# A change to a kernel

A Trainium2 kernel in Tile for eight cores. Each change is traced through the code before it is run; then its result is given, and at the end why.

## The inputs

From the reference program:

~~~python
D_MODEL = 2048
BATCH = 1
SEQ = 256
DEPTH = 1
CHUNK = 64
Q_BLOCK = 128
POOL_WINDOWS = (2, 4, 8, 16)
POOL_GROUPS = 4
POOL_WIDTH = D_MODEL // 2
POOL_GROUP_DIM = POOL_WIDTH // POOL_GROUPS
N_HEADS = 8
HEAD_DIM = D_MODEL // 32
V_DIM = 2 * HEAD_DIM
QK_WIDTH = N_HEADS * 2 * HEAD_DIM
ATTN_WIDTH = N_HEADS * V_DIM
N_BRANCHES = 2
IN_COLS = POOL_WIDTH + 2 * QK_WIDTH + ATTN_WIDTH + N_BRANCHES * D_MODEL
NUM_BUCKETS = 32
MAX_DISTANCE = 128
PEER_HEADS = 8
N_KEYS = 128
N_EXPERTS = N_KEYS * N_KEYS
PEER_KEY_DIM = 256
PEER_HALF = PEER_KEY_DIM // 2
PEER_TOPK = 16
PEER_TOKEN_BLOCK = 128
PLE_DIM = 256
ALPHA = (2 * DEPTH) ** 0.25
BETA = (8 * DEPTH) ** -0.25
LN_EPS = 1e-5
MASK_VALUE = -1e30
kernel_name = "hybrid_pool_diffattn_peer_deepnorm"
_drawn_inputs = setup_float32
def setup_float32(seed: int = 0) -> dict:
    key = jax.random.key(0)
    ks = jax.random.split(key, 32)
    f32 = jnp.float32
    nrm = lambda k, shape, s: jax.random.normal(k, shape, f32) * s
    L, D = DEPTH, D_MODEL
    return {
        "x": nrm(ks[0], (BATCH, SEQ, D), 1.0),
        "p": nrm(ks[1], (DEPTH, BATCH, SEQ, PLE_DIM), 1.0),
        "ln_in_g": 1.0 + nrm(ks[2], (D,), 0.02),
        "ln_in_b": nrm(ks[3], (D,), 0.02),
        "w_in": nrm(ks[4], (L, D, IN_COLS), D ** -0.5),
        "pool_grp_w": nrm(ks[5], (L, POOL_GROUPS, POOL_GROUP_DIM, POOL_GROUP_DIM), POOL_GROUP_DIM ** -0.5),
        "pool_scale": 1.0 + nrm(ks[6], (L, POOL_WIDTH), 0.1),
        "lambda_q1": nrm(ks[7], (L, HEAD_DIM), 0.1),
        "lambda_k1": nrm(ks[8], (L, HEAD_DIM), 0.1),
        "lambda_q2": nrm(ks[9], (L, HEAD_DIM), 0.1),
        "lambda_k2": nrm(ks[10], (L, HEAD_DIM), 0.1),
        "subln_g": 1.0 + nrm(ks[11], (L, V_DIM), 0.02),
        "w_branch_pool": nrm(ks[12], (L, POOL_WIDTH, D), POOL_WIDTH ** -0.5 * BETA),
        "w_branch_attn": nrm(ks[13], (L, ATTN_WIDTH, D), ATTN_WIDTH ** -0.5 * BETA),
        "gate_b": nrm(ks[14], (L, N_BRANCHES, D), 0.1),
        "w_out": nrm(ks[15], (L, D, D), D ** -0.5 * BETA),
        "ln1_g": 1.0 + nrm(ks[16], (L, D), 0.02),
        "ln1_b": nrm(ks[17], (L, D), 0.02),
        "peer_wq": nrm(ks[18], (L, D, PEER_HEADS * PEER_KEY_DIM), D ** -0.5),
        "peer_keys1": nrm(ks[19], (L, N_KEYS, PEER_HALF), PEER_HALF ** -0.5),
        "peer_keys2": nrm(ks[20], (L, N_KEYS, PEER_HALF), PEER_HALF ** -0.5),
        "peer_u": nrm(ks[21], (L, N_EXPERTS, D), D ** -0.5),
        "peer_v": nrm(ks[22], (L, N_EXPERTS, D), BETA),
        "ple_w": nrm(ks[23], (L, PLE_DIM, D), PLE_DIM ** -0.5 * BETA),
        "ple_gate_w": nrm(ks[24], (L, D, D), D ** -0.5),
        "ln2_g": 1.0 + nrm(ks[25], (L, D), 0.02),
        "ln2_b": nrm(ks[26], (L, D), 0.02),
        "rel_bias": nrm(ks[27], (NUM_BUCKETS, N_HEADS), 0.5),
    }
def setup_float32(seed=0):
    import zlib
    import numpy as np
    out = dict(_drawn_inputs(seed))
    spreads = {}
    factors = {'lambda_k1': 187.576,
     'lambda_q2': 5.488,
     'lambda_k2': 8.0,
     'subln_g': 4.167,
     'ln2_g': 20.352,
     'ln2_b': 21.593,
     'lambda_q1': 27.642}
    for name, (base, spread) in spreads.items():
        noise = np.random.default_rng([zlib.crc32(name.encode()), seed]).standard_normal(out[name].shape)
        drawn = base * np.exp(spread * noise) if base else spread * noise
        out[name] = __import__('jax').numpy.asarray(drawn.astype(out[name].dtype))
    for name, factor in factors.items():
        out[name] = (out[name] * factor).astype(out[name].dtype)
    return out
def setup_inputs():
    return {k: jnp.asarray(v).astype(jnp.bfloat16) for k, v in setup_float32(0).items()}
~~~

## The kernel

This version passes the check below. Parts that the changes do not touch are left out, as marked.

~~~python
import numpy as np
import concourse.bass as bass
from concourse import mybir
BF = mybir.dt.bfloat16
F32 = mybir.dt.float32
U32 = mybir.dt.uint32
OP = mybir.AluOpType
ACT = mybir.ActivationFunctionType
AX = mybir.AxisListType
ALPHA = 2.0 ** 0.25
DEPTH = 4
YP = ((0, 6), (6, 12), (12, 16))
FP = ((0, 6), (6, 10), (10, 14), (14, 16))
EPS = 1e-5
ALL8 = ("core_a", "core_b", "hbm")
BUCKET_STARTS = [0, 1, 2, 3, 4, 5, 6, 7, 8, 12, 16, 23, 32, 46, 64, 91]
WINDOWS = (2, 4, 8, 16)
def input_shard_spec():
    return {
        "w_branch_pool": (None, None, ALL8),
        "w_branch_attn": (None, None, ALL8),
        "gate_b": (None, None, ALL8),
# ... lines 23 to 30 left out
def _constants():
    import ml_dtypes
    bf = ml_dtypes.bfloat16
    ident = np.eye(128, dtype=np.float32)
    flip = ident[:, ::-1]
    iota = np.tile(np.arange(128, dtype=np.float32)[None, :], (128, 1))
# ... lines 37 to 49 left out
def kernel(tc, ins, outs):
# ... lines 51 to 54 left out
    pool_d = nc.inline_tensor(pool_np, name="c_pool")
    pid = nc.sync.partition_id()
    K = 1024
    with (
# ... lines 59 to 61 left out
        tc.psum_pool(name="ptr", bufs=2) as ptr,
        tc.psum_pool(name="psm", bufs=2) as psm,
        tc.tile_pool(name="dram", bufs=1, space=bass.MemoryType.DRAM) as dram,
    ):
        def at(kb, shape, dt, name):
            return big.tile(shape, dt, name=name, offset=int(kb * K))
        def acc():
            return pacc.tile([128, 512], F32, name="acc")
        def tr():
            return ptr.tile([128, 1024], BF, name="tr")
        def sm():
            return psm.tile([128, 512], F32, name="sm")
        queue = []
        def load(out, in_):
            d = nc.sync.dma_start(out=out, in_=in_)
            if len(queue) >= DEPTH:
                tc.add_manual_dep(
                    d.ins, queue[-DEPTH].ins.name,
                    mybir.DependencyInfo(mybir.DependencyClass.Sync, mybir.DependencyReason.DATA),
                    reason="bounded load queue",
                )
            queue.append(d)
        uT = at(0, [128, 16, 2048], BF, "uT")
        win = at(64, [128, 16, 1024], BF, "win")
        xt = at(96, [128, 2, 2048], BF, "xt")
        xh = at(104, [128, 2, 2048], BF, "xh")
        xnT = at(178, [128, 16, 256], BF, "xnT")
# ... lines 89 to 91 left out
        wbp = at(96, [128, 8, 256], BF, "wbp")
        wba = at(100, [128, 8, 256], BF, "wba")
        wout = at(104, [128, 2, 2048], BF, "wout")
        grpw = at(190, [128, 8, 256], BF, "grpw")
        ident = small.tile([128, 384], BF, name="ident")
        idt = ident[:, 0:128]
        flip = ident[:, 128:256]
        iota = ident[:, 256:384]
        Pm = at(120, [128, 2, 256], BF, "Pm")
        xs = ins["x"]
# ... lines 102 to 104 left out
                    xt[:, t, hf * 1024:(hf + 1) * 1024],
                    xs[0, t * 128:(t + 1) * 128, hf * 1024:(hf + 1) * 1024],
                )
        xo = at(194, [32, 2048], BF, "xo")
        nc.scalar.dma_start(out=xo[:], in_=xs[0, bass.ds(nc.scalar.partition_id() * 32, 32), :])
        nc.scalar.dma_start(out=ident[:], in_=misc_d[:, :])
        rows = at(198, [128, 128], BF, "rows")
        nc.vector.memset(rows[:], 0.0)
        for i, nm in enumerate(("ln_in_g", "ln_in_b", "ln1_g", "ln1_b", "ln2_g", "ln2_b")):
# ... lines 114 to 124 left out
        for i, nm in enumerate(("lambda_q1", "lambda_k1", "lambda_q2", "lambda_k2")):
# ... lines 126 to 128 left out
        rb = small.tile([32, 1], BF, name="rb")
        nc.scalar.dma_start(out=rb[:], in_=ins["rel_bias"][:, :], allow_slow_non_contiguous=True)
        w3 = ins["w_in"][0, :, :].rearrange("(c p) n -> p c n", p=128)
        for c0 in range(0, 16, 8):
            for dst, src in ((0, 0), (128, 3072), (256, 1024), (384, 2048)):
                load(win[:, c0:c0 + 8, dst:dst + 128], w3[:, c0:c0 + 8, bass.ds(pid * 128 + src, 128)])
        eps_c = small.tile([128, 1], F32, name="eps_c")
        nc.gpsimd.memset(eps_c[:], EPS)
        mhalf = small.tile([128, 1], F32, name="mhalf")
        nc.gpsimd.memset(mhalf[:], -0.5)
        ones_f = small.tile([128, 128], F32, name="ones_f")
# ... lines 140 to 142 left out
        cols = small.tile([128, 128], F32, name="cols")
# ... lines 144 to 146 left out
        g2 = cols[:, 64:80]
        hgb = small.tile([128, 4], F32, name="hgb")
        nc.vector.tensor_scalar(hgb[:], cols[:, 104:108], 0.5, None, OP.mult)
        subg = small.tile([128, 1], F32, name="subg")
# ... lines 151 to 154 left out
        lsum = small.tile([128, 2], F32, name="lsum")
        nc.vector.reduce_sum(lsum[:], lprod[:], AX.X)
        lexp = small.tile([128, 2], F32, name="lexp")
        nc.scalar.activation(lexp[:], lsum[:], ACT.Exp)
        nlam = small.tile([128, 1], F32, name="nlam")
# ... lines 160 to 166 left out
        bv_d = dram.tile([512], BF, name="bv_d")
# ... lines 168 to 176 left out
        mv = small.tile([128, 2, 2], F32, name="mv")
        rstd = small.tile([128, 2], F32, name="rstd")
# ... lines 179 to 185 left out
        for t in range(2):
            ve = small.tile([128, 1], F32, name=f"ve{t}")
# ... lines 188 to 209 left out
                        xnT[:, k, :], tp[:, c * 256:(c + 1) * 256], ACT.Identity,
                        bias=b_in[:, k:k + 1], scale=g_in[:, k:k + 1],
                    )
        identf = small.tile([32, 32], F32, name="identf")
        nc.gpsimd.tensor_copy(identf[:], ident[0:32, 0:32])
        agb = small.tile([128, 32], F32, name="agb")
        nc.vector.tensor_scalar(agb[:], cols[:, 0:32], ALPHA, None, OP.mult)
        xoh = at(112, [32, 2048], F32, "xoh")
        so = small.tile([32, 8], F32, name="so")
# ... lines 219 to 228 left out
        xno = at(202, [128, 16, 32], F32, "xno")
# ... lines 230 to 235 left out
            xno[:], xo_p[:].rearrange("p (k t) -> p k t", k=16), agb[:, 0:16].unsqueeze(2).to_broadcast([128, 16, 32]), OP.mult
        )
        nc.vector.tensor_tensor(xno[:], xno[:], agb[:, 16:32].unsqueeze(2).to_broadcast([128, 16, 32]), OP.add)
        nc.scalar.dma_start(
            out=Pm[:], in_=pool_d[bass.ds(nc.scalar.partition_id(), 1), :, :].rearrange("o (t p) n -> p (o t) n", p=128)
        )
        for dst, src in ((512, 4096), (768, 6144)):
            for c0 in range(0, 16, 8):
                load(win[:, c0:c0 + 8, dst:dst + 256], w3[:, c0:c0 + 8, bass.ds(pid * 256 + src, 256)])
        u3 = ins["peer_u"][0].rearrange("(e p) d -> e p d", p=128)
        uraw = {}
        def load_u(e, kb):
            uraw[e] = at(kb, [128, 2048], BF, f"ur{e}")
            load(uraw[e][:], u3[e])
        def flip_u(e):
            for h in range(2):
                tp = tr()
                for k in range(8):
                    nc.tensor.transpose(
                        tp[:, k * 128:(k + 1) * 128], uraw[e][:, (h * 8 + k) * 128:(h * 8 + k + 1) * 128], idt
                    )
                dst = uT[:, h * 8:h * 8 + 8, e * 128:(e + 1) * 128]
                src = tp[:].rearrange("p (k e) -> p k e", k=8)
                if h == 0:
                    nc.vector.tensor_copy(dst, src)
                else:
                    nc.scalar.copy(dst, src)
        load_u(0, 112)
        load_u(1, 116)
        load(grpw[:], ins["pool_grp_w"][0].rearrange("g (k p) n -> p (g k) n", p=128))
        load(wbp[:], ins["w_branch_pool"][0].rearrange("(c p) n -> p c n", p=128))
        load(wba[:], ins["w_branch_attn"][0].rearrange("(c p) n -> p c n", p=128))
        wo3 = ins["w_out"][0].rearrange("(c p) n -> p c n", p=128)
        a_xv = [acc() for _ in range(2)]
        a_qk = [acc() for _ in range(2)]
        for k in range(16):
            for t in range(2):
                nc.tensor.matmul(
                    a_xv[t][:, 0:256], xnT[:, k, t * 128:(t + 1) * 128], win[:, k, 0:256],
                    start=k == 0, stop=k == 15,
                )
            for j in range(2):
                nc.tensor.matmul(
                    a_qk[j][:, 0:256], win[:, k, 256 + 128 * j:384 + 128 * j], xnT[:, k, :],
                    start=k == 0, stop=k == 15,
                )
        xv = at(122, [128, 2, 256], BF, "xv")
        qkT = at(123, [128, 2, 256], BF, "qkT")
        nc.vector.tensor_copy(xv[:, 0, :], a_xv[0][:, 0:256])
# ... lines 285 to 294 left out
        yr = [at(136 + b / 2, [128, 8, e - b, 32], BF, f"yr{b}") for b, e in YP]
        x1g = [at(144 + 4 * i, [128, 8, 8, 32], BF, f"x1g{i}") for i in range(2)]
        x1s = at(123, [128, 16, 32], BF, "x1s")
        def x1(k):
            return x1g[k // 8][:, :, k % 8, :]
        sk = at(131, [16, 8, 96], BF, "sk")
        rk = at(177, [128, 96], BF, "rk")
        es = at(202, [128, 8, 64], BF, "es")
        er = at(176, [128, 8, 64], BF, "er")
        Gs = at(186, [128, 8, 16, 32], BF, "Gs")
        Gr = at(152, [128, 8, 16, 32], BF, "Gr")
        fs = [at(186 + b / 2, [128, 8, e - b, 32], BF, f"fs{b}") for b, e in FP]
        fr = [at(160 + b / 2, [128, 8, e - b, 32], BF, f"fr{b}") for b, e in FP]
# ... lines 308 to 312 left out
        ) as cc:
            sems = iter(cc.sems)
            def send(out, in_, **kw):
                s = next(sems)
                inc = cc.remote_dma_broadcast_einops(out[:], in_, remote_sem=s, **kw)
                cc.wait_inc(s, inc, acquire=[out[:]])
            send(mixg, mix[:], repeat="R p f -> S p R f")
            nmx = small.tile([128, 2, 2], F32, name="nmx")
            zs = small.tile([128, 2, 2], F32, name="zs")
            pr = at(196, [128, 2, 256], F32, "pr")
            aa = at(194, [128, 2, 256], BF, "aa")
            aT = at(125, [128, 2, 256], BF, "aT")
            aT_p = tr()
            for t in range(2):
                km = 128 * (t + 1)
                sc = [acc(), acc()]
                for a in range(2):
                    nc.tensor.matmul(
                        sc[a][:, 0:km], flip, biasH[:, t, 0:km], start=True, stop=False
                    )
                    nc.tensor.matmul(
                        sc[a][:, 0:km], qkT[64 * a:64 * a + 64, 0, t * 128:(t + 1) * 128],
                        qkT[64 * a:64 * a + 64, 1, 0:km], start=False, stop=True,
                    )
                mx = small.tile([128, 2], F32, name=f"mx{t}")
                for a in range(2):
                    nc.vector.reduce_max(mx[:, a:a + 1], sc[a][:, 0:km], AX.X)
                nc.vector.tensor_scalar(nmx[:, t, :], mx[:], -1.0, None, OP.mult)
# ... lines 341 to 344 left out
                rz = small.tile([128, 2], F32, name=f"rz{t}")
                nc.vector.reciprocal(rz[:], zs[:, t, :])
                rl = small.tile([128, 1], F32, name=f"rl{t}")
                nc.vector.tensor_tensor(rl[:], rz[:, 1:2], nlam[:], OP.mult)
                nc.vector.tensor_scalar(pr[:, 1, 0:km], pr[:, 1, 0:km], rl[:], None, OP.mult)
                nc.vector.scalar_tensor_tensor(
                    aa[:, t, 0:km], pr[:, 0, 0:km], rz[:, 0:1], pr[:, 1, 0:km], OP.mult, OP.add
                )
                for kt in range(t + 1):
                    nc.tensor.transpose(
                        aT_p[:, kt * 256 + t * 128:kt * 256 + t * 128 + 128], aa[:, t, kt * 128:(kt + 1) * 128], idt
                    )
                nc.vector.tensor_copy(
                    aT[:, 0:t + 1, t * 128:(t + 1) * 128],
                    aT_p[:, 0:512].rearrange("p (k q) -> p k q", k=2)[:, 0:t + 1, t * 128:(t + 1) * 128],
                )
            yT_p = tr()
            for t in range(2):
                o_p = sm()
                for kt in range(t + 1):
                    nc.tensor.matmul(
                        o_p[:, 0:128], aT[:, kt, t * 128:(t + 1) * 128], xv[:, kt, 128:256],
# ... lines 367 to 369 left out
                ms = small.tile([128, 1], F32, name=f"ms{t}")
                nc.scalar.activation(sq[:], o_p[:, 0:128], ACT.Square, accum_out=ms[:])
                ms2 = small.tile([128, 1], F32, name=f"msb{t}")
                nc.vector.tensor_scalar(ms2[:], ms[:], 1.0 / 128.0, EPS, OP.mult, OP.add)
                ra = small.tile([128, 1], F32, name=f"ra{t}")
                nc.gpsimd.tensor_tensor(ra[:], ms2[:], mhalf[:], OP.pow)
                yn = at(195 + t * 0.25, [128, 128], BF, f"yn{t}")
                nc.vector.tensor_scalar(yn[:], o_p[:, 0:128], ra[:], None, OP.mult)
                nc.tensor.transpose(yT_p[:, t * 128:(t + 1) * 128], yn[:], idt)
            nc.vector.tensor_scalar(yaT[:], yT_p[:, 0:256], subg[:], None, OP.mult)
            send(yag, yaT[:], repeat="R p f -> S p R f")
            for j2 in range(4):
                yp_p = acc()
                for o in range(2):
                    j = 2 * j2 + o
# ... lines 385 to 389 left out
                    nc.vector.tensor_scalar(
                        ypT[:, j, :], yp_p[:, o * 256:(o + 1) * 256], cols[:, 96 + j:97 + j], None, OP.mult
                    )
            gt = at(126, [128, 4, 256], BF, "gt")
            for j2 in range(2):
                g_p = acc()
                for o in range(2):
                    j = 2 * j2 + o
                    for k in range(16):
                        nc.tensor.matmul(
                            g_p[:, o * 256:(o + 1) * 256], win[:, k, 512 + j * 128:640 + j * 128], xnT[:, k, :],
                            start=k == 0, stop=k == 15,
                        )
                    nc.scalar.activation(
                        gt[:, j, :], g_p[:, o * 256:(o + 1) * 256], ACT.Tanh, bias=hgb[:, j:j + 1], scale=0.5
                    )
            nc.scalar.preload_act_table(ACT.Sqrt)
            for e in range(2):
                flip_u(e)
            load_u(2, 112)
            load(wout[:], wo3)
            load_u(3, 116)
            m0 = at(120, [128, 2, 256], F32, "m0")
            m1 = at(196, [128, 2, 256], F32, "m1")
            mb = at(122, [128, 2, 256], BF, "mb")
# ... lines 415 to 421 left out
                nc.vector.scalar_tensor_tensor(
                    m0[:, o, :], gt[:, o, :], 1.0, bp_p[:, o * 256:(o + 1) * 256], OP.add, OP.mult
                )
            ba_p = acc()
            for o in range(2):
                for k in range(8):
                    nc.tensor.matmul(
# ... lines 429 to 432 left out
                    m1[:, o, :], gt[:, 2 + o, :], 1.0, ba_p[:, o * 256:(o + 1) * 256], OP.add, OP.mult
                )
                nc.vector.tensor_tensor(mb[:, o, :], m0[:, o, :], m1[:, o, :], OP.add)
            x1own = at(96, [128, 16, 32], F32, "x1own")
            pstA = at(124, [128, 16, 2, 32], F32, "pst")
            for p4, (b, e) in enumerate(YP):
                for h2 in range((e - b) // 2):
# ... lines 440 to 451 left out
                    else:
                        nc.vector.tensor_scalar(dst, src, 0.5, None, OP.mult)
                send(yr[p4], ys[p4][:], rearrange="R p S k t -> S p R k t")
            def norm(nm, recv, pieces, res, pst, kb):
                t_p = sm()
                for piece, (b, e) in zip(recv, pieces):
                    n = e - b
                    s_p = sm()
                    for r in range(8):
                        nc.tensor.matmul(
                            s_p[:, 0:32 * n], idt, piece[:, r, :, :].rearrange("p k t -> p (k t)"),
                            start=r == 0, stop=r == 7,
                        )
                    nc.vector.tensor_tensor(
                        pst[:, b:e, 0, :], s_p[:, 0:32 * n].rearrange("p (k t) -> p k t", k=n), res[:, b:e, :], OP.add
                    )
                    nc.scalar.activation(pst[:, b:e, 1, :], pst[:, b:e, 0, :], ACT.Square)
                    for k in range(b, e):
                        nc.tensor.matmul(
                            t_p[:, 0:64], ones_f[:], pst[:, k, :, :].rearrange("p a t -> p (a t)"),
                            start=k == 0, stop=k == 15,
                        )
                mur = at(kb, [128, 2, 32], F32, f"mur{nm}")
                nc.vector.tensor_copy(mur[:, 0, :], t_p[:, 0:32])
                m2 = at(kb + 0.25, [128, 32], F32, f"m2{nm}")
                nc.vector.tensor_tensor(m2[:], mur[:, 0, :], mur[:, 0, :], OP.mult)
                nc.vector.scalar_tensor_tensor(m2[:], t_p[:, 32:64], EPS, m2[:], OP.add, OP.subtract)
                nc.scalar.activation(m2[:], m2[:], ACT.Sqrt)
                nc.vector.reciprocal(mur[:, 1, :], m2[:])
                return mur
            def bk(ap, n=8):
                return ap.unsqueeze(1).to_broadcast([128, n, 32])
            mur = norm("a", yr, YP, xno, pstA, 195.5)
            xc = at(120, [128, 16, 32], F32, "xc")
            for i in range(2):
                h = slice(8 * i, 8 * i + 8)
# ... lines 488 to 498 left out
            nc.vector.tensor_scalar(base[:], x1own[:], ALPHA, None, OP.mult)
            nc.scalar.preload_act_table(ACT.Exp)
            wq = at(186, [128, 16, 256], BF, "wq")
            for e in range(2, 4):
                flip_u(e)
            for e in range(4, 12):
                load_u(e, 64 + 4 * (e - 4))
            load(wq[:], ins["peer_wq"][0].rearrange("(c p) n -> p c n", p=128))
            load_u(12, 112)
            load_u(13, 116)
            for e in range(4, 12):
                flip_u(e)
            load_u(14, 64)
            load_u(15, 68)
            for e in range(12, 16):
                flip_u(e)
            plg = at(178, [128, 16, 256], BF, "plg")
            load(plg[:], ins["ple_gate_w"][0].rearrange("(c p) n -> p c n", p=128))
            plw = at(98, [128, 2, 256], BF, "plw")
            load(plw[:], ins["ple_w"][0].rearrange("(c p) n -> p c n", p=128))
            pn = at(123, [128, 2, 256], BF, "pn")
            load(pn[:], ins["p"][0, 0].rearrange("(t p) n -> p t n", p=128))
            kn = at(124, [128, 2, 128], BF, "kn")
            load(kn[:, 0, :], ins["peer_keys1"][0])
            load(kn[:, 1, :], ins["peer_keys2"][0])
            kT = at(177.25, [128, 2, 128], BF, "kT")
            pT = at(99, [128, 2, 256], BF, "pT")
            tp = tr()
            for i in range(2):
                nc.tensor.transpose(tp[:, i * 128:(i + 1) * 128], kn[:, i, :], idt)
                for t in range(2):
                    nc.tensor.transpose(
                        tp[:, 256 + i * 256 + t * 128:384 + i * 256 + t * 128], pn[:, t, i * 128:(i + 1) * 128], idt
                    )
            nc.vector.tensor_copy(kT[:].rearrange("p a b -> p (a b)"), tp[:, 0:256])
            nc.vector.tensor_copy(pT[:].rearrange("p a b -> p (a b)"), tp[:, 256:768])
            vv = [None] * 16
            v3 = ins["peer_v"][0].rearrange("(e p) d -> e p d", p=128)
            for e in (10, 11, 2, 3, 4, 5, 6, 7, 0, 1, 12, 13, 8, 9, 14, 15):
                ve_ = at(64 + 4 * e, [128, 2048], BF, f"v{e}")
                load(ve_[:], v3[e])
                vv[e] = ve_
            qT = at(143, [128, 2, 256], BF, "qT")
            qL = at(135, [128, 2, 256], BF, "qL")
            for i in range(2):
# ... lines 544 to 548 left out
                    )
                nc.scalar.copy(qT[:, i, :], q_p[:, 0:256])
                nc.vector.tensor_tensor(qL[:, i, :], q_p[:, 0:256], qT[:, i, :], OP.subtract)
            tpk = tr()
            for t in range(2):
                s_p = sm()
                for i in range(2):
# ... lines 556 to 583 left out
                ncm = small.tile([128, 1], F32, name=f"ncm{t}")
                nc.vector.tensor_scalar(ncm[:], cv[:, 0:1], -1.0, None, OP.mult)
                ex = at(133 + (384 + 832 * t) / K, [128, 16], F32, f"ex{t}")
                z = small.tile([128, 1], F32, name=f"z{t}")
                nc.scalar.activation(ex[:], cv[:], ACT.Exp, bias=ncm[:], accum_out=z[:])
                rzz = small.tile([128, 1], F32, name=f"rzz{t}")
# ... lines 590 to 607 left out
                    )
                    with nc.allow_low_precision("exact small integers"):
                        nc.vector.reduce_sum(pk[:, i, :], eq[:], AX.X)
                for i in range(3):
                    nc.tensor.transpose(
                        tpk[0:16, i * 256 + t * 128:i * 256 + t * 128 + 128], pk[:, i, :], idt
                    )
            for i in range(3):
                nc.vector.tensor_copy(
                    sk[:, :, i * 32:(i + 1) * 32],
                    tpk[0:16, i * 256:(i + 1) * 256].rearrange("p (s t) -> p s t", s=8),
                )
            send(rk, sk[:], rearrange="R j S f -> S (R j) f")
            oh1 = at(128, [128, 32, 128], BF, "oh1")
            oh2 = at(178, [128, 32, 128], BF, "oh2")
            rkf = at(143, [128, 96], F32, "rkf")
            nc.vector.tensor_copy(rkf[:], rk[:])
            for t in range(32):
                nc.vector.tensor_scalar(
                    oh1[:, t, :], iota, rkf[:, t:t + 1], rkf[:, 64 + t:65 + t], OP.is_equal, OP.mult
                )
                nc.vector.tensor_scalar(oh2[:, t, :], iota, rkf[:, 32 + t:33 + t], None, OP.is_equal)
            for t4 in range(8):
                gp = sm()
                for j in range(4):
                    t = t4 * 4 + j
                    nc.tensor.matmul(
# ... lines 635 to 640 left out
                else:
                    nc.vector.tensor_copy(dst, src)
            send(Gr, Gs[:], rearrange="R p S i t -> S p R i t")
            for i in range(2):
                e_p = acc()
                for k in range(16):
                    nc.tensor.matmul(
# ... lines 648 to 652 left out
                        e_p[:, 256:512], plw[:, kk, i * 128:(i + 1) * 128], pT[:, kk, :],
                        start=kk == 0, stop=kk == 1,
                    )
                th = at(203, [128, 256], F32, "th")
                nc.scalar.activation(th[:], e_p[:, 0:256], ACT.Tanh, scale=0.5)
                nc.vector.tensor_scalar(th[:], th[:], 0.5, 0.5, OP.mult, OP.add)
                nc.vector.tensor_tensor(
# ... lines 660 to 664 left out
            nc.vector.tensor_tensor(basef, basef, er[:].rearrange("p r f -> p (r f)"), OP.add)
            dg = at(136, [128, 16, 128], BF, "dg")
            for k in range(16):
                nc.gpsimd.tensor_scalar(dg[:, k, :], idt, g2[:, k:k + 1], None, OP.mult)
            bq = at(140, [128, 512], BF, "bq")
            for q in range(4):
                nc.sync.dma_start(
                    out=bq[32 * q:32 * q + 32, :], in_=ins["ln2_b"][:].flatten()[q * 512:(q + 1) * 512].partition_broadcast(32)
                )
            hg = at(194, [128, 16, 256], BF, "hg")
            for e2 in range(8):
                h_p = acc()
                for o in range(2):
                    e = 2 * e2 + o
                    for k in range(16):
                        nc.tensor.matmul(
                            h_p[:, o * 256:(o + 1) * 256], uT[:, k, e * 128:(e + 1) * 128], x1(k),
                            start=k == 0, stop=k == 15,
                        )
                nc.scalar.activation(
                    hg[:, 2 * e2:2 * e2 + 2, :].rearrange("p a b -> p (a b)"), h_p[:], ACT.Gelu
                )
            for e in range(16):
                hv = hg[:, e, :].rearrange("p (r t) -> p r t", r=8)
# ... lines 689 to 708 left out
                send(fr[p4], fs[p4][:], rearrange="R p S k t -> S p R k t")
            nc.scalar.preload_act_table(ACT.Sqrt)
            pstB = at(128, [128, 16, 2, 32], F32, "pstB")
            mur = norm("b", fr, FP, base, pstB, 143.5)
            zf = at(133, [128, 4, 4, 32], BF, "zf")
            zt = at(134, [128, 4, 4, 32], F32, "zt")
            pz = pstB[:, :, 0, :].rearrange("p (q m) t -> p q m t", q=4)
# ... lines 716 to 738 left out
~~~

## The check

Each version is built for the chip and then run in the instruction-level simulator with its race detector on. The run must end, and the outputs must be finite and agree with the reference within bounds. A version can fail by a data race, a semaphore race, a deadlock, NaN or inf, wrong values, a read of memory that it has not written, or a refusal by the build. The simulator fills memory that was never written with NaN and refuses most reads of bytes that still belong to an earlier tile. Tile gives a tile its slot at its first write; tiles of one tag take their slots in the order in which the code first writes them, while other ready work may be reordered; a deadlock over slots is found when the kernel is built.

## Change 1, to the kernel above

~~~diff
--- before.py
+++ after.py
@@ -1,3 +1,4 @@
+from collections import deque
 import numpy as np
 import concourse.bass as bass
 from concourse import mybir
@@ -8,7 +9,7 @@
 ACT = mybir.ActivationFunctionType
 AX = mybir.AxisListType
 ALPHA = 2.0 ** 0.25
-DEPTH = 4
+DEPTH = 3
 YP = ((0, 6), (6, 12), (12, 16))
 FP = ((0, 6), (6, 10), (10, 14), (14, 16))
 EPS = 1e-5
@@ -62,6 +63,9 @@
         tc.psum_pool(name="ptr", bufs=2) as ptr,
         tc.psum_pool(name="psm", bufs=2) as psm,
         tc.tile_pool(name="dram", bufs=1, space=bass.MemoryType.DRAM) as dram,
+        tc.manual_schedule(
+            engines={mybir.EngineType.PE, mybir.EngineType.SP, mybir.EngineType.Pool}
+        ),
     ):
         def at(kb, shape, dt, name):
             return big.tile(shape, dt, name=name, offset=int(kb * K))
@@ -81,6 +85,12 @@
                     reason="bounded load queue",
                 )
             queue.append(d)
+        fillers = deque()
+        def pump(ns):
+            while fillers and ns > 0:
+                cost, emit = fillers.popleft()
+                emit()
+                ns -= cost
         uT = at(0, [128, 16, 2048], BF, "uT")
         win = at(64, [128, 16, 1024], BF, "win")
         xt = at(96, [128, 2, 2048], BF, "xt")
@@ -105,8 +115,6 @@
                     xt[:, t, hf * 1024:(hf + 1) * 1024],
                     xs[0, t * 128:(t + 1) * 128, hf * 1024:(hf + 1) * 1024],
                 )
-        xo = at(194, [32, 2048], BF, "xo")
-        nc.scalar.dma_start(out=xo[:], in_=xs[0, bass.ds(nc.scalar.partition_id() * 32, 32), :])
         nc.scalar.dma_start(out=ident[:], in_=misc_d[:, :])
         rows = at(198, [128, 128], BF, "rows")
         nc.vector.memset(rows[:], 0.0)
@@ -132,6 +140,12 @@
         for c0 in range(0, 16, 8):
             for dst, src in ((0, 0), (128, 3072), (256, 1024), (384, 2048)):
                 load(win[:, c0:c0 + 8, dst:dst + 128], w3[:, c0:c0 + 8, bass.ds(pid * 128 + src, 128)])
+        pid_a = nc.scalar.partition_id()
+        xo = at(194, [32, 2048], BF, "xo")
+        nc.scalar.dma_start(out=xo[:], in_=xs[0, bass.ds(pid_a * 32, 32), :])
+        nc.scalar.dma_start(
+            out=Pm[:], in_=pool_d[bass.ds(pid_a, 1), :, :].rearrange("o (t p) n -> p (o t) n", p=128)
+        )
         eps_c = small.tile([128, 1], F32, name="eps_c")
         nc.gpsimd.memset(eps_c[:], EPS)
         mhalf = small.tile([128, 1], F32, name="mhalf")
@@ -210,8 +224,69 @@
                         xnT[:, k, :], tp[:, c * 256:(c + 1) * 256], ACT.Identity,
                         bias=b_in[:, k:k + 1], scale=g_in[:, k:k + 1],
                     )
+        for dst, src in ((512, 4096), (768, 6144)):
+            for c0 in range(0, 16, 8):
+                load(win[:, c0:c0 + 8, dst:dst + 256], w3[:, c0:c0 + 8, bass.ds(pid * 256 + src, 256)])
+        u3 = ins["peer_u"][0].rearrange("(e p) d -> e p d", p=128)
+        uraw = {}
+        def load_u(e, kb):
+            uraw[e] = at(kb, [128, 2048], BF, f"ur{e}")
+            load(uraw[e][:], u3[e])
+        halves = []
+        def flip_u(e):
+            for h in range(2):
+                box = {}
+                def one(k, h=h, box=box):
+                    if k == 0:
+                        box["tp"] = tr()
+                    tp = box["tp"]
+                    nc.tensor.transpose(
+                        tp[:, k * 128:(k + 1) * 128], uraw[e][:, (h * 8 + k) * 128:(h * 8 + k + 1) * 128], idt
+                    )
+                    if k == 7:
+                        dst = uT[:, h * 8:h * 8 + 8, e * 128:(e + 1) * 128]
+                        src = tp[:].rearrange("p (k e) -> p k e", k=8)
+                        if len(halves) % 5 in (0, 2, 4):
+                            nc.vector.tensor_copy(dst, src)
+                        else:
+                            nc.scalar.copy(dst, src)
+                        halves.append(e)
+                for k in range(8):
+                    fillers.append((66, lambda k=k, one=one: one(k)))
+        load(grpw[:], ins["pool_grp_w"][0].rearrange("g (k p) n -> p (g k) n", p=128))
+        load(wbp[:], ins["w_branch_pool"][0].rearrange("(c p) n -> p c n", p=128))
+        load(wba[:], ins["w_branch_attn"][0].rearrange("(c p) n -> p c n", p=128))
+        wo3 = ins["w_out"][0].rearrange("(c p) n -> p c n", p=128)
+        wout_loaded = []
+        gt = at(126, [128, 4, 256], BF, "gt")
+        def gate(j):
+            box = {}
+            def one(k):
+                if k == 0:
+                    box["p"] = acc()
+                g_p = box["p"]
+                nc.tensor.matmul(
+                    g_p[:, 0:256], win[:, k, 512 + j * 128:640 + j * 128], xnT[:, k, :], start=k == 0, stop=k == 15
+                )
+                if k == 15:
+                    nc.scalar.activation(gt[:, j, :], g_p[:, 0:256], ACT.Tanh, bias=hgb[:, j:j + 1], scale=0.5)
+            for k in range(16):
+                fillers.append((131, lambda k=k: one(k)))
+        a_xv = [acc() for _ in range(2)]
+        a_qk = [acc() for _ in range(2)]
+        for k in range(16):
+            for t in range(2):
+                nc.tensor.matmul(
+                    a_xv[t][:, 0:256], xnT[:, k, t * 128:(t + 1) * 128], win[:, k, 0:256],
+                    start=k == 0, stop=k == 15,
+                )
+            for j in range(2):
+                nc.tensor.matmul(
+                    a_qk[j][:, 0:256], win[:, k, 256 + 128 * j:384 + 128 * j], xnT[:, k, :],
+                    start=k == 0, stop=k == 15,
+                )
         identf = small.tile([32, 32], F32, name="identf")
-        nc.gpsimd.tensor_copy(identf[:], ident[0:32, 0:32])
+        nc.vector.tensor_copy(identf[:], ident[0:32, 0:32])
         agb = small.tile([128, 32], F32, name="agb")
         nc.vector.tensor_scalar(agb[:], cols[:, 0:32], ALPHA, None, OP.mult)
         xoh = at(112, [32, 2048], F32, "xoh")
@@ -236,49 +311,6 @@
             xno[:], xo_p[:].rearrange("p (k t) -> p k t", k=16), agb[:, 0:16].unsqueeze(2).to_broadcast([128, 16, 32]), OP.mult
         )
         nc.vector.tensor_tensor(xno[:], xno[:], agb[:, 16:32].unsqueeze(2).to_broadcast([128, 16, 32]), OP.add)
-        nc.scalar.dma_start(
-            out=Pm[:], in_=pool_d[bass.ds(nc.scalar.partition_id(), 1), :, :].rearrange("o (t p) n -> p (o t) n", p=128)
-        )
-        for dst, src in ((512, 4096), (768, 6144)):
-            for c0 in range(0, 16, 8):
-                load(win[:, c0:c0 + 8, dst:dst + 256], w3[:, c0:c0 + 8, bass.ds(pid * 256 + src, 256)])
-        u3 = ins["peer_u"][0].rearrange("(e p) d -> e p d", p=128)
-        uraw = {}
-        def load_u(e, kb):
-            uraw[e] = at(kb, [128, 2048], BF, f"ur{e}")
-            load(uraw[e][:], u3[e])
-        def flip_u(e):
-            for h in range(2):
-                tp = tr()
-                for k in range(8):
-                    nc.tensor.transpose(
-                        tp[:, k * 128:(k + 1) * 128], uraw[e][:, (h * 8 + k) * 128:(h * 8 + k + 1) * 128], idt
-                    )
-                dst = uT[:, h * 8:h * 8 + 8, e * 128:(e + 1) * 128]
-                src = tp[:].rearrange("p (k e) -> p k e", k=8)
-                if h == 0:
-                    nc.vector.tensor_copy(dst, src)
-                else:
-                    nc.scalar.copy(dst, src)
-        load_u(0, 112)
-        load_u(1, 116)
-        load(grpw[:], ins["pool_grp_w"][0].rearrange("g (k p) n -> p (g k) n", p=128))
-        load(wbp[:], ins["w_branch_pool"][0].rearrange("(c p) n -> p c n", p=128))
-        load(wba[:], ins["w_branch_attn"][0].rearrange("(c p) n -> p c n", p=128))
-        wo3 = ins["w_out"][0].rearrange("(c p) n -> p c n", p=128)
-        a_xv = [acc() for _ in range(2)]
-        a_qk = [acc() for _ in range(2)]
-        for k in range(16):
-            for t in range(2):
-                nc.tensor.matmul(
-                    a_xv[t][:, 0:256], xnT[:, k, t * 128:(t + 1) * 128], win[:, k, 0:256],
-                    start=k == 0, stop=k == 15,
-                )
-            for j in range(2):
-                nc.tensor.matmul(
-                    a_qk[j][:, 0:256], win[:, k, 256 + 128 * j:384 + 128 * j], xnT[:, k, :],
-                    start=k == 0, stop=k == 15,
-                )
         xv = at(122, [128, 2, 256], BF, "xv")
         qkT = at(123, [128, 2, 256], BF, "qkT")
         nc.vector.tensor_copy(xv[:, 0, :], a_xv[0][:, 0:256])
@@ -299,7 +331,6 @@
             return x1g[k // 8][:, :, k % 8, :]
         sk = at(131, [16, 8, 96], BF, "sk")
         rk = at(177, [128, 96], BF, "rk")
-        es = at(202, [128, 8, 64], BF, "es")
         er = at(176, [128, 8, 64], BF, "er")
         Gs = at(186, [128, 8, 16, 32], BF, "Gs")
         Gr = at(152, [128, 8, 16, 32], BF, "Gr")
@@ -322,10 +353,23 @@
             pr = at(196, [128, 2, 256], F32, "pr")
             aa = at(194, [128, 2, 256], BF, "aa")
             aT = at(125, [128, 2, 256], BF, "aT")
-            aT_p = tr()
+            load(wout[:], wo3)
+            load_u(0, 112)
+            load_u(1, 116)
+            for j in range(2):
+                gate(j)
+            for e in range(2):
+                flip_u(e)
+            fillers.append((0, lambda: load_u(2, 112)))
+            fillers.append((0, lambda: load_u(3, 116)))
+            for j in range(2, 4):
+                gate(j)
+            fillers.append((0, lambda: [load_u(e, 64 + 4 * (e - 4)) for e in range(4, 12)]))
+            scs = []
             for t in range(2):
                 km = 128 * (t + 1)
                 sc = [acc(), acc()]
+                scs.append(sc)
                 for a in range(2):
                     nc.tensor.matmul(
                         sc[a][:, 0:km], flip, biasH[:, t, 0:km], start=True, stop=False
@@ -334,6 +378,10 @@
                         sc[a][:, 0:km], qkT[64 * a:64 * a + 64, 0, t * 128:(t + 1) * 128],
                         qkT[64 * a:64 * a + 64, 1, 0:km], start=False, stop=True,
                     )
+            aT_p = sm()[:].bitcast(BF)
+            for t in range(2):
+                km = 128 * (t + 1)
+                sc = scs[t]
                 mx = small.tile([128, 2], F32, name=f"mx{t}")
                 for a in range(2):
                     nc.vector.reduce_max(mx[:, a:a + 1], sc[a][:, 0:km], AX.X)
@@ -350,6 +398,7 @@
                 nc.vector.scalar_tensor_tensor(
                     aa[:, t, 0:km], pr[:, 0, 0:km], rz[:, 0:1], pr[:, 1, 0:km], OP.mult, OP.add
                 )
+                pump(2600 if t == 0 else 1500)
                 for kt in range(t + 1):
                     nc.tensor.transpose(
                         aT_p[:, kt * 256 + t * 128:kt * 256 + t * 128 + 128], aa[:, t, kt * 128:(kt + 1) * 128], idt
@@ -358,9 +407,12 @@
                     aT[:, 0:t + 1, t * 128:(t + 1) * 128],
                     aT_p[:, 0:512].rearrange("p (k q) -> p k q", k=2)[:, 0:t + 1, t * 128:(t + 1) * 128],
                 )
-            yT_p = tr()
+            yT_p = sm()[:].bitcast(BF)
+            yns = []
             for t in range(2):
-                o_p = sm()
+                if t == 1:
+                    pump(400)
+                o_p = acc()
                 for kt in range(t + 1):
                     nc.tensor.matmul(
                         o_p[:, 0:128], aT[:, kt, t * 128:(t + 1) * 128], xv[:, kt, 128:256],
@@ -375,9 +427,14 @@
                 nc.gpsimd.tensor_tensor(ra[:], ms2[:], mhalf[:], OP.pow)
                 yn = at(195 + t * 0.25, [128, 128], BF, f"yn{t}")
                 nc.vector.tensor_scalar(yn[:], o_p[:, 0:128], ra[:], None, OP.mult)
-                nc.tensor.transpose(yT_p[:, t * 128:(t + 1) * 128], yn[:], idt)
+                yns.append(yn)
+            pump(1500)
+            for t in range(2):
+                nc.tensor.transpose(yT_p[:, t * 128:(t + 1) * 128], yns[t][:], idt)
             nc.vector.tensor_scalar(yaT[:], yT_p[:, 0:256], subg[:], None, OP.mult)
             send(yag, yaT[:], repeat="R p f -> S p R f")
+            while fillers:
+                pump(1)
             for j2 in range(4):
                 yp_p = acc()
                 for o in range(2):
@@ -390,25 +447,9 @@
                     nc.vector.tensor_scalar(
                         ypT[:, j, :], yp_p[:, o * 256:(o + 1) * 256], cols[:, 96 + j:97 + j], None, OP.mult
                     )
-            gt = at(126, [128, 4, 256], BF, "gt")
-            for j2 in range(2):
-                g_p = acc()
-                for o in range(2):
-                    j = 2 * j2 + o
-                    for k in range(16):
-                        nc.tensor.matmul(
-                            g_p[:, o * 256:(o + 1) * 256], win[:, k, 512 + j * 128:640 + j * 128], xnT[:, k, :],
-                            start=k == 0, stop=k == 15,
-                        )
-                    nc.scalar.activation(
-                        gt[:, j, :], g_p[:, o * 256:(o + 1) * 256], ACT.Tanh, bias=hgb[:, j:j + 1], scale=0.5
-                    )
             nc.scalar.preload_act_table(ACT.Sqrt)
-            for e in range(2):
+            for e in range(2, 12):
                 flip_u(e)
-            load_u(2, 112)
-            load(wout[:], wo3)
-            load_u(3, 116)
             m0 = at(120, [128, 2, 256], F32, "m0")
             m1 = at(196, [128, 2, 256], F32, "m1")
             mb = at(122, [128, 2, 256], BF, "mb")
@@ -422,6 +463,7 @@
                 nc.vector.scalar_tensor_tensor(
                     m0[:, o, :], gt[:, o, :], 1.0, bp_p[:, o * 256:(o + 1) * 256], OP.add, OP.mult
                 )
+            pump(500)
             ba_p = acc()
             for o in range(2):
                 for k in range(8):
@@ -433,6 +475,7 @@
                     m1[:, o, :], gt[:, 2 + o, :], 1.0, ba_p[:, o * 256:(o + 1) * 256], OP.add, OP.mult
                 )
                 nc.vector.tensor_tensor(mb[:, o, :], m0[:, o, :], m1[:, o, :], OP.add)
+            pump(1000)
             x1own = at(96, [128, 16, 32], F32, "x1own")
             pstA = at(124, [128, 16, 2, 32], F32, "pst")
             for p4, (b, e) in enumerate(YP):
@@ -452,10 +495,12 @@
                     else:
                         nc.vector.tensor_scalar(dst, src, 0.5, None, OP.mult)
                 send(yr[p4], ys[p4][:], rearrange="R p S k t -> S p R k t")
-            def norm(nm, recv, pieces, res, pst, kb):
+            def norm(nm, recv, pieces, res, pst, kb, gaps):
                 t_p = sm()
-                for piece, (b, e) in zip(recv, pieces):
+                done = []
+                for piece, (b, e), gap in zip(recv, pieces, gaps):
                     n = e - b
+                    pump(gap)
                     s_p = sm()
                     for r in range(8):
                         nc.tensor.matmul(
@@ -466,7 +511,10 @@
                         pst[:, b:e, 0, :], s_p[:, 0:32 * n].rearrange("p (k t) -> p k t", k=n), res[:, b:e, :], OP.add
                     )
                     nc.scalar.activation(pst[:, b:e, 1, :], pst[:, b:e, 0, :], ACT.Square)
-                    for k in range(b, e):
+                    if e == 16:
+                        pump(500)
+                    done.extend(range(b, e))
+                    for k in done if e == 16 else ():
                         nc.tensor.matmul(
                             t_p[:, 0:64], ones_f[:], pst[:, k, :, :].rearrange("p a t -> p (a t)"),
                             start=k == 0, stop=k == 15,
@@ -481,7 +529,7 @@
                 return mur
             def bk(ap, n=8):
                 return ap.unsqueeze(1).to_broadcast([128, n, 32])
-            mur = norm("a", yr, YP, xno, pstA, 195.5)
+            mur = norm("a", yr, YP, xno, pstA, 195.5, (1500, 500, 1500))
             xc = at(120, [128, 16, 32], F32, "xc")
             for i in range(2):
                 h = slice(8 * i, 8 * i + 8)
@@ -499,22 +547,14 @@
             nc.vector.tensor_scalar(base[:], x1own[:], ALPHA, None, OP.mult)
             nc.scalar.preload_act_table(ACT.Exp)
             wq = at(186, [128, 16, 256], BF, "wq")
-            for e in range(2, 4):
-                flip_u(e)
-            for e in range(4, 12):
-                load_u(e, 64 + 4 * (e - 4))
             load(wq[:], ins["peer_wq"][0].rearrange("(c p) n -> p c n", p=128))
             load_u(12, 112)
             load_u(13, 116)
-            for e in range(4, 12):
-                flip_u(e)
-            load_u(14, 64)
-            load_u(15, 68)
-            for e in range(12, 16):
+            for e in (12, 13):
                 flip_u(e)
             plg = at(178, [128, 16, 256], BF, "plg")
             load(plg[:], ins["ple_gate_w"][0].rearrange("(c p) n -> p c n", p=128))
-            plw = at(98, [128, 2, 256], BF, "plw")
+            plw = at(202, [128, 2, 256], BF, "plw")
             load(plw[:], ins["ple_w"][0].rearrange("(c p) n -> p c n", p=128))
             pn = at(123, [128, 2, 256], BF, "pn")
             load(pn[:], ins["p"][0, 0].rearrange("(t p) n -> p t n", p=128))
@@ -522,7 +562,12 @@
             load(kn[:, 0, :], ins["peer_keys1"][0])
             load(kn[:, 1, :], ins["peer_keys2"][0])
             kT = at(177.25, [128, 2, 128], BF, "kT")
-            pT = at(99, [128, 2, 256], BF, "pT")
+            pT = at(203, [128, 2, 256], BF, "pT")
+            pump(7000)
+            load_u(14, 64)
+            load_u(15, 68)
+            for e in (14, 15):
+                flip_u(e)
             tp = tr()
             for i in range(2):
                 nc.tensor.transpose(tp[:, i * 128:(i + 1) * 128], kn[:, i, :], idt)
@@ -532,12 +577,31 @@
                     )
             nc.vector.tensor_copy(kT[:].rearrange("p a b -> p (a b)"), tp[:, 0:256])
             nc.vector.tensor_copy(pT[:].rearrange("p a b -> p (a b)"), tp[:, 256:768])
+            hg = at(194, [128, 16, 256], BF, "hg")
+            hbox = {}
+            def expert(e):
+                while halves.count(e) < 2:
+                    pump(1)
+                if e % 2 == 0:
+                    hbox["p"] = acc()
+                h_p = hbox["p"]
+                o = e % 2
+                for k in range(16):
+                    nc.tensor.matmul(
+                        h_p[:, o * 256:(o + 1) * 256], uT[:, k, e * 128:(e + 1) * 128], x1(k),
+                        start=k == 0, stop=k == 15,
+                    )
+                if o:
+                    nc.scalar.activation(
+                        hg[:, e - 1:e + 1, :].rearrange("p a b -> p (a b)"), h_p[:], ACT.Gelu
+                    )
             vv = [None] * 16
             v3 = ins["peer_v"][0].rearrange("(e p) d -> e p d", p=128)
-            for e in (10, 11, 2, 3, 4, 5, 6, 7, 0, 1, 12, 13, 8, 9, 14, 15):
-                ve_ = at(64 + 4 * e, [128, 2048], BF, f"v{e}")
-                load(ve_[:], v3[e])
-                vv[e] = ve_
+            def load_v(*order):
+                for e in order:
+                    ve_ = at(64 + 4 * e, [128, 2048], BF, f"v{e}")
+                    load(ve_[:], v3[e])
+                    vv[e] = ve_
             qT = at(143, [128, 2, 256], BF, "qT")
             qL = at(135, [128, 2, 256], BF, "qL")
             for i in range(2):
@@ -549,7 +613,9 @@
                     )
                 nc.scalar.copy(qT[:, i, :], q_p[:, 0:256])
                 nc.vector.tensor_tensor(qL[:, i, :], q_p[:, 0:256], qT[:, i, :], OP.subtract)
-            tpk = tr()
+            load_v(8, 9, 2, 3, 4, 5, 6, 7, 12, 13, 14, 15)
+            expert(0)
+            pks = []
             for t in range(2):
                 s_p = sm()
                 for i in range(2):
@@ -608,9 +674,16 @@
                     )
                     with nc.allow_low_precision("exact small integers"):
                         nc.vector.reduce_sum(pk[:, i, :], eq[:], AX.X)
+                pks.append(pk)
+            for e in range(1, 5):
+                expert(e)
+            while fillers:
+                pump(1)
+            tpk = tr()
+            for t in range(2):
                 for i in range(3):
                     nc.tensor.transpose(
-                        tpk[0:16, i * 256 + t * 128:i * 256 + t * 128 + 128], pk[:, i, :], idt
+                        tpk[0:16, i * 256 + t * 128:i * 256 + t * 128 + 128], pks[t][:, i, :], idt
                     )
             for i in range(3):
                 nc.vector.tensor_copy(
@@ -619,7 +692,7 @@
                 )
             send(rk, sk[:], rearrange="R j S f -> S (R j) f")
             oh1 = at(128, [128, 32, 128], BF, "oh1")
-            oh2 = at(178, [128, 32, 128], BF, "oh2")
+            oh2 = at(104, [128, 32, 128], BF, "oh2")
             rkf = at(143, [128, 96], F32, "rkf")
             nc.vector.tensor_copy(rkf[:], rk[:])
             for t in range(32):
@@ -627,7 +700,12 @@
                     oh1[:, t, :], iota, rkf[:, t:t + 1], rkf[:, 64 + t:65 + t], OP.is_equal, OP.mult
                 )
                 nc.vector.tensor_scalar(oh2[:, t, :], iota, rkf[:, 32 + t:33 + t], None, OP.is_equal)
+            load_v(0, 1)
+            for e in range(5, 10):
+                expert(e)
             for t4 in range(8):
+                if t4 % 2:
+                    expert(10 + t4 // 2)
                 gp = sm()
                 for j in range(4):
                     t = t4 * 4 + j
@@ -641,6 +719,10 @@
                 else:
                     nc.vector.tensor_copy(dst, src)
             send(Gr, Gs[:], rearrange="R p S i t -> S p R i t")
+            load_v(10, 11)
+            for e in range(14, 16):
+                expert(e)
+            es = at(135, [128, 8, 64], BF, "es")
             for i in range(2):
                 e_p = acc()
                 for k in range(16):
@@ -653,7 +735,7 @@
                         e_p[:, 256:512], plw[:, kk, i * 128:(i + 1) * 128], pT[:, kk, :],
                         start=kk == 0, stop=kk == 1,
                     )
-                th = at(203, [128, 256], F32, "th")
+                th = at(143, [128, 256], F32, "th")
                 nc.scalar.activation(th[:], e_p[:, 0:256], ACT.Tanh, scale=0.5)
                 nc.vector.tensor_scalar(th[:], th[:], 0.5, 0.5, OP.mult, OP.add)
                 nc.vector.tensor_tensor(
@@ -665,24 +747,11 @@
             nc.vector.tensor_tensor(basef, basef, er[:].rearrange("p r f -> p (r f)"), OP.add)
             dg = at(136, [128, 16, 128], BF, "dg")
             for k in range(16):
-                nc.gpsimd.tensor_scalar(dg[:, k, :], idt, g2[:, k:k + 1], None, OP.mult)
+                nc.vector.tensor_scalar(dg[:, k, :], idt, g2[:, k:k + 1], None, OP.mult)
             bq = at(140, [128, 512], BF, "bq")
             for q in range(4):
                 nc.sync.dma_start(
                     out=bq[32 * q:32 * q + 32, :], in_=ins["ln2_b"][:].flatten()[q * 512:(q + 1) * 512].partition_broadcast(32)
-                )
-            hg = at(194, [128, 16, 256], BF, "hg")
-            for e2 in range(8):
-                h_p = acc()
-                for o in range(2):
-                    e = 2 * e2 + o
-                    for k in range(16):
-                        nc.tensor.matmul(
-                            h_p[:, o * 256:(o + 1) * 256], uT[:, k, e * 128:(e + 1) * 128], x1(k),
-                            start=k == 0, stop=k == 15,
-                        )
-                nc.scalar.activation(
-                    hg[:, 2 * e2:2 * e2 + 2, :].rearrange("p a b -> p (a b)"), h_p[:], ACT.Gelu
                 )
             for e in range(16):
                 hv = hg[:, e, :].rearrange("p (r t) -> p r t", r=8)
@@ -709,7 +778,7 @@
                 send(fr[p4], fs[p4][:], rearrange="R p S k t -> S p R k t")
             nc.scalar.preload_act_table(ACT.Sqrt)
             pstB = at(128, [128, 16, 2, 32], F32, "pstB")
-            mur = norm("b", fr, FP, base, pstB, 143.5)
+            mur = norm("b", fr, FP, base, pstB, 143.5, (0, 0, 0, 0))
             zf = at(133, [128, 4, 4, 32], BF, "zf")
             zt = at(134, [128, 4, 4, 32], F32, "zt")
             pz = pstB[:, :, 0, :].rearrange("p (q m) t -> p q m t", q=4)
~~~

### Trace

1. The diff, hunk by hunk.
 - `DEPTH` goes 4 to 3, so each `load` depends on `queue[-3]`. `tc.manual_schedule` fixes program order on PE, SP and Pool.
 - `fillers`/`pump` defer emission.
 - The `xo` (194) and `Pm` (120) DMAs move and share `pid_a`.
 - The second `win` load, `u3`, `flip_u`, `grpw`, `wbp`, `wba` and the q/k/v matmuls move ahead of the `xno` section. `gate(j)` replaces the gate loop (tag acc, `gt` at 126).
 - `identf` and `dg` move from Pool to Vector.
 - Attention: four `sc` tiles at once; `aT_p` and `yT_p` use sm with a bitcast; `o_p` uses acc.
 - `norm` gets gaps, and its `t_p` matmuls move to the end.
 - The `peer_u` loads and flips are spread out. `plw` goes to 202, `pT` to 203, `oh2` to 104, `es` to 135, `th` to 143.
 - `expert(e)` replaces the h loop, and `load_v` is split.

2. PSUM budget. `ptr` has 2 slots, `psm` 2, and `a_xv` plus `a_qk` hold four acc tiles together. Each tile is 2 KiB, one bank, so eight banks give four acc slots, a number the passing code already needs. The left-out `xo_p` now follows those four. If it were an acc tile, would PE block? It would need one of the four released, which takes a copy such as `nc.vector.tensor_copy(xv[:, 0, :], a_xv[0][:, 0:256])`. Vector is not among the manual engines, and that copy needs nothing from `xo_p`, so no cycle follows.

3. Attention accs. `scs` takes four. `pump(2600)` at t=0 runs gate 0 (16 × 131 = 2096) and four matmuls of gate 1 (2620 in all). Gates 0 and 1 take the fifth and sixth acc, the slots of `sc[0]` and `sc[1]` of t=0. Their readers, `reduce_max` and the Exp in the left-out lines, are written before that pump. `pump(1500)` at t=1 runs gate 1's other twelve (1572). `o_p` for t=0 and t=1 take the t=1 `sc` slots, also read by then. The partial gate 1 group has its own bank, so the `aT_p` transposes cannot clear its bits; the Trainium skill's PSUM page confines that clearing to the accessed bank.

4. The sm transposes. `sm()[:].bitcast(BF)` makes 512 fp32 into 1024 bf16 columns; `aT_p` uses up to 512 and `yT_p` 256. Only the `[:, 0:t + 1, ...]` blocks that were transposed are copied. Runs are 128 wide and start even, so every 2-byte pair fills an aligned word. `yn0` is 195 to 195.25 and `yn1` 195.25 to 195.5, so both can live until the late transposes. Two sm tiles are live and two slots exist.

5. Fillers in the first part. `pump(400)` emits seven transposes, and the next `pump(1500)` emits 23 (1518). Closures bind `e` through `flip_u`'s parameter and `k`, `one` through defaults. `load_u(2, 112)` sits after both flips of experts 0 and 1, so `ur0` has been read. The load of experts 4 to 11 into 64..96 sits behind gates 2 and 3, the last printed readers of `win`. `while fillers: pump(1)` empties the queue before `yp_p`.

6. Can SP block on a flip not yet emitted? Experts 2 to 11 are 160 transposes. Before `load_u(12, 112)` the pumps emit 8 + 16 + 23 + 8 + 23 + 8 = 86, which is experts 2 to 6 and six of expert 7. Hence `ur2` and `ur3` are finished, and 112 and 116 can be reused. Experts 12 and 13 add 32, leaving 106. `pump(7000)` covers 106 × 66 = 6996, so all of them go. `ur4` and `ur5` at 64 and 68 are then read before `load_u(14, 64)` and `load_u(15, 68)`. No half-filled `tr` tile is open when `tp = tr()` follows.

7. `load_v(8, 9, 2..7, 12..15)`. 72..96 held `ur6` to `ur11`, 112..120 held `ur12` and `ur13`; all are flipped. 96..104 held `wbp`, `wba` and `x1own`, last read for `base` in the printed lines; `plw` and `pT` have left 98 and 99. 120..128 held `xc`, `pn`, `kn` and others, whose PE readers precede. `load_v(0, 1)` follows the second drain, so `ur14` and `ur15` are flipped. `load_v(10, 11)` at 104..112 follows the `gp` matmuls that read `oh2`.

8. Relocated tiles. `oh2` is 8 KiB, 104..112, over the finished `wout`; its old place 178..186 would hold it behind the live `plg` under fixed PE order. `plw` 202..203 and `pT` 203..204 replace `xno` (202..204), read in `norm("a")`. `hg` is 194..202 and stops at `plw`. `es` 135..136 overlays `oh1` (128..136) after its last `gp`. `th` 143..144 overlays `rkf` and `qT`, both read earlier. `zt` 134..136 comes after `es` is sent. The earlier `wout` at 104..112 overlays `xh`, whose normalisation is past. Left-out tiles cannot be placed.

9. `norm` with two sm slots. First writes run `s_p` of each piece, then `t_p`. Each `s_p` is freed by the Vector add into `pst`. `done` holds 0..15 at the last piece, so `start` at 0 and `stop` at 15 match. In `norm("b")` the gaps are 0 and `fillers` is empty.

10. Experts. Calls cover 0, 1–4, 5–9, 10–13 (odd `t4`) and 14–15, sixteen in all. `halves.count(e) < 2` never spins: 0 to 13 are flipped before `expert(0)`, and 14, 15 drain before `tpk`. Expert 4's open acc is closed by expert 5, with only tr between. The second half's `start` clears bits, not data, so the finished first half survives. Gelu first writes `hg` in expert 1, after top-k. `pks` keeps both `pk`; even if they shared bytes, the t=0 transposes come first on PE.

11. Pool order. `pow` follows `send(mixg...)`, and later sends keep code order, the same on every core, with each send ahead of its own wait. `identf` and `dg` on Vector are legal: SBUF in and out, fp32 `[128,1]` scalar. The number of sends is unchanged.

12. Weighing. The riskiest new access is `load_u(12, 112)` over `ur2` on an in-order SP queue, with flips emitted lazily; the 86 transposes pumped before it close that. The remaining doubt is a left-out tile under the earlier `wout`, `gt`, `Pm` or `hg`, which would show as a deadlock over space. The printed lines yield no fault, so a pass is forecast.

Verdict before the run: it passes the check (chance of passing: 75 in 100).

### Result

The version passed the check.

## Why change 1 passed

A near version deadlocked:

~~~text
concourse.bass_interp.DeadlockException: Deadlock detected!
Tile v0_1441 (needed by I-1442, InstDMACopy from kernel.py::80) is waiting for a slot of tag 'offset=65536 bytes=4096 bufs=1 align_bytes=32' of pool 'big' (bufs=1); all of that tag's slots are held by ur14_1102.
Tile oh2_1358 (needed by I-1362, InstTensorScalarPtr from kernel.py::693) is waiting for a slot of tag 'offset=182272 bytes=8192 bufs=1 align_bytes=32' of pool 'big' (bufs=1); all of that tag's slots are held by plg_958.
If the tiles on a line above must be live at the same time, raise bufs= for their tag or give some of them another tag.
[cut]
~~~

From that version to this one (the hunks that bear on the fault; 6 others are left out):

~~~diff
--- before.py
+++ after.py
@@ -671,4 +678,6 @@
             for e in range(1, 5):
                 expert(e)
+            while fillers:
+                pump(1)
             tpk = tr()
             for t in range(2):
@@ -684,5 +693,5 @@
             send(rk, sk[:], rearrange="R j S f -> S (R j) f")
             oh1 = at(128, [128, 32, 128], BF, "oh1")
-            oh2 = at(178, [128, 32, 128], BF, "oh2")
+            oh2 = at(104, [128, 32, 128], BF, "oh2")
             rkf = at(143, [128, 96], F32, "rkf")
             nc.vector.tensor_copy(rkf[:], rk[:])
@@ -692,10 +701,5 @@
                 )
                 nc.vector.tensor_scalar(oh2[:, t, :], iota, rkf[:, 32 + t:33 + t], None, OP.is_equal)
-            vv = [None] * 16
-            v3 = ins["peer_v"][0].rearrange("(e p) d -> e p d", p=128)
-            for e in (10, 11, 2, 3, 4, 5, 6, 7, 0, 1, 12, 13, 8, 9, 14, 15):
-                ve_ = at(64 + 4 * e, [128, 2048], BF, f"v{e}")
-                load(ve_[:], v3[e])
-                vv[e] = ve_
+            load_v(0, 1)
             for e in range(5, 10):
                 expert(e)
@@ -716,6 +720,8 @@
                     nc.vector.tensor_copy(dst, src)
             send(Gr, Gs[:], rearrange="R p S i t -> S p R i t")
+            load_v(10, 11)
             for e in range(14, 16):
                 expert(e)
+            es = at(135, [128, 8, 64], BF, "es")
             for i in range(2):
                 e_p = acc()
~~~

The easiest place to break is `oh2`. The change adds `tc.manual_schedule` with PE in it, so PE keeps code order: the `gp` matmuls, then the `e_p` matmuls. `plg` occupies 178 to 186 KiB until the `e_p` group has read it (its operand lines are left out, so likely the last reader).

The near version put `oh2` at 178 (182272 bytes). The message has `oh2_1358` waiting for a slot held by `plg_958`. `gp` needs `oh2`, `oh2` needs `plg` freed, and `plg` is freed only by matmuls behind `gp`: a cycle. That PE order comes from the code; the wait comes from the message.

`oh2 = at(104, ...)` breaks the cycle: `wout` there has been read, and `load_v(10, 11)`, which needs 104 to 112, now comes after the `gp` loop.

The message's other line, `v0_1441` waiting for `ur14_1102`, is likely a consequence. With no drain, expert 14's flips were probably pumped only by `expert(14)`, behind the stuck `gp`; the near version's other pumps are not all printed. Now `while fillers:` / `pump(1)` runs before `tpk`, and `load_v(0, 1)` follows it.

The kernel before the change also had `oh2` and `plg` at 178. Without a manual PE order, `e_p` could be scheduled ahead of `gp`; its experts 14 and 15 were flipped straight after loading.

On a chip. No chip run of this version is shown, and a pass in the simulator leaves that open.

The trace in hindsight. The forecast was right. Step 8 decided it: it says `oh2`'s "old place 178..186 would hold it behind the live `plg` under fixed PE order", which is the cycle in the message. Steps 7 and 10 give the drain before `load_v(0, 1)`. The counts recompute: 86 transposes pumped before `load_u(12, 112)`, then 74 + 32 = 106, and 106 × 66 = 6996, under 7000. Step 12 named `load_u(12, 112)` as the riskiest access, while the near run broke at `oh2`. Steps 2, 3 and 8 rested partly on left-out lines (the `pacc` size, the Exp readers, unseen tiles); the pass settles the doubt about a slot deadlock there.

To carry over. When a change fixes PE program order, check each tile placed at a reused offset: the last PE reader of the old tile must come in code before the first PE instruction that needs the new one, deferred work included.
